# A change to a kernel

A Trainium2 kernel in Tile. Each change is traced through the code before it is run; then its result is given, and at the end why.

## The inputs

From the reference program:

~~~python
D_MODEL = 1024
BATCH = 1
SEQ = 512
DEPTH = 1
CHUNK = 64
HEAD_DIM = 64
N_HEADS_FOX = 8
N_HEADS_CHUNK = 8
WIDTH_FOX = N_HEADS_FOX * HEAD_DIM
WIDTH_CHUNK = N_HEADS_CHUNK * HEAD_DIM
LEFT_CHUNKS = 8
BAND_CHUNKS = LEFT_CHUNKS + 1
REL_CLIP = 128
Q_BLOCK = 128
D_FF = 2816
CONV_WIDTH = 3
LN_EPS = 1e-5
N_MOD = 6
PROJ_SIZES = (WIDTH_FOX, WIDTH_FOX, WIDTH_FOX, N_HEADS_FOX,
              WIDTH_CHUNK, WIDTH_CHUNK, WIDTH_CHUNK, D_MODEL, D_MODEL)
PROJ_COLS = sum(PROJ_SIZES)
N_META = 16
EPS = 1e-6
ATT_HEADS = 8
ATT_KV_HEADS = 2
ATT_HEAD_DIM = 64
WINDOW = 128
WINDOW_CHUNKS = WINDOW // CHUNK
GLA_HEADS = 4
GLA_DK = 64
GLA_DV = 128
GLA_GATE_RANK = 16
GLA_GATE_TEMP = 16.0
ATT_Q = ATT_HEADS * ATT_HEAD_DIM
ATT_KV = ATT_KV_HEADS * ATT_HEAD_DIM
GLA_QK = GLA_HEADS * GLA_DK
GLA_V = GLA_HEADS * GLA_DV
SPLITS = (ATT_Q, ATT_KV, ATT_KV, GLA_QK, GLA_QK, GLA_V, GLA_V, GLA_GATE_RANK, D_MODEL, D_MODEL)
_drawn_inputs = setup_inputs
def setup_inputs(seed=0):
    out = dict(first_inputs(seed))
    for name, value in second_inputs(seed + 1).items():
        if name != "x":
            out[name + "_2"] = value
    return out
def setup_inputs(seed=0):
    import zlib
    import numpy as np
    out = dict(_drawn_inputs(seed))
    spreads = {}
    factors = {'rel_bias': 4.532,
     'conv_b': 8.0,
     'b_ada': 5.327,
     'ln1_b': 4.207,
     'ln2_b': 4.463,
     'ffn1_norm_2': 5.965,
     'mix_norm_2': 4.459,
     'gla_gate_b_2': 4.647,
     'gla_out_norm_2': 23.419,
     'att_sinks_2': 64.0,
     'ffn2_norm_2': 21.76}
    for name, (base, spread) in spreads.items():
        noise = np.random.default_rng([zlib.crc32(name.encode()), seed]).standard_normal(out[name].shape)
        drawn = base * np.exp(spread * noise) if base else spread * noise
        out[name] = __import__('jax').numpy.asarray(drawn.astype(out[name].dtype))
    for name, factor in factors.items():
        out[name] = (out[name] * factor).astype(out[name].dtype)
    return out
~~~

## The kernel

This version passes the check below. Parts that the changes do not touch are left out, as marked.

~~~python
from contextlib import ExitStack
from collections import deque
import concourse.bass as bass
import concourse.tile as tile
from concourse import mybir
from concourse._compat import with_exitstack
F32 = mybir.dt.float32
F32R = mybir.dt.float32r
BF16 = mybir.dt.bfloat16
I32 = mybir.dt.int32
AF = mybir.ActivationFunctionType
ALU = mybir.AluOpType
AX = mybir.AxisListType
PSUM = bass.MemoryType.PSUM
P = 128
S = 512
D = 1024
KD = D // P
DFF = 2816
NM = 16
T2 = S + NM
# ... lines 22 to 40 left out
ROWS = {"b_f": (0, 8), "sinks": (8, 8), "ln1_g": (16, D), "ln1_b": (16 + D, D),
# ... lines 42 to 52 left out
):
    nc = tc.nc
    V, A, G, PE, SP = nc.vector, nc.scalar, nc.gpsimd, nc.tensor, nc.sync
    const = ctx.enter_context(tc.tile_pool(name="const", bufs=1))
# ... lines 57 to 59 left out
    wp = ctx.enter_context(tc.tile_pool(name="wp", bufs=1))
# ... lines 61 to 63 left out
    pp = ctx.enter_context(tc.tile_pool(name="pp", bufs=1, space=PSUM))
    ctr = [0]
    def nm(p):
        ctr[0] += 1
        return f"{p}{ctr[0]}"
    def bank(dt=F32):
        return pp.tile([P, 512], dt, name=nm("ps"), tag="ps", bufs=8)
    NACT = 56
    def act(dt=F32):
        return ap_.tile([P, SLOT], dt, name=nm("a"), tag="a", bufs=NACT)
    def tmp(dt=F32):
        return tp.tile([P, SLOT], dt, name=nm("t"), tag="t", bufs=5)
    def ptile():
        return act()
    def small(n, tag=None, bufs=4):
        return sp_.tile([P, n], F32, name=nm("s"), tag=tag or f"s{n}", bufs=bufs)
    col_sb = const.tile([P, NCOLS], F32, name="col_sb")
    ident = const.tile([P, P], F32, name="ident")
    ones = const.tile([P, P], F32, name="ones")
# ... lines 83 to 87 left out
    ident16 = const.tile([P, P], BF16, name="ident16")
    mask16 = const.tile([P, P], BF16, name="mask16")
    mhalf = const.tile([P, 4], F32, name="mhalf")
    bf_bc = const.tile([P, 8], F32, name="bf_bc")
    sink_bc = const.tile([P, 8], F32, name="sink_bc")
    glaw_sb = const.tile([33, 256], F32, name="glaw_sb")
    cond = const.tile([P, 8], F32, name="cond")
    modc = const.tile([P, 4, 8], F32, name="modc")
    metaT = const.tile([P, KD * NM], F32, name="metaT")
    meta_sb = const.tile([NM, D], F32, name="meta_sb")
    def col(name, i=0, n=1):
        o, _ = COLS[name]
        return col_sb[:, o + i:o + i + n]
    def row_bc(name, c0, n):
        o, _ = ROWS[name]
        return rows[0:1, o + c0:o + c0 + n].partition_broadcast(P)
    WQ = []
    def wadd(parts, sz, fn=None):
        WQ.append((parts, sz, fn))
    w_state = {"dma": 0, "split": 0, "use": 0, "pool": 0}
    w_raw, w_h, w_l = {}, {}, {}
# ... lines 109 to 114 stand in the diff
            t = wp.tile([P, WSZ], F32, name=nm("wr"), tag="wr", bufs=RAWB)
            for fn in WQ[i][0]:
# ... lines 117 to 123 stand in the diff
        _, n, fn = WQ[i]
        if fn is not None:
            fn(raw)
        else:
            h = wp.tile([P, WSZ], F32R, name=nm("wh"), tag="wh", bufs=HLB)
# ... lines 129 to 134 stand in the diff
        w_dma(i + 1 + RAWB)
    def w_special(n):
        while n and WQ[w_state["split"]][2] is not None:
            w_split_one()
            n -= 1
    def w_next():
        while WQ[w_state["use"]][2] is not None:
            if w_state["use"] >= w_state["split"]:
                w_split_one()
            w_state["use"] += 1
        while w_state["split"] <= w_state["use"]:
            w_split_one()
        i = w_state["use"]
        w_state["use"] += 1
        return w_h.pop(i), w_l.pop(i)
    def w_ahead(held=1):
        while w_state["split"] < len(WQ):
            ahead = sum(1 for i in range(w_state["use"], w_state["split"]) if WQ[i][2] is None)
            if ahead >= HLB - held and WQ[w_state["split"]][2] is None:
                break
            w_split_one()
    def load_kn(src, r0, nk, c0, n, k_off=0, c_off=0, stride=None):
        stride = stride or n
        def fn(t):
            dst = t[:, :].rearrange("p (a) -> p a")[:, k_off * stride:(k_off + nk) * stride]
            dst = dst.rearrange("p (k n) -> p k n", n=stride)[:, :, c_off:c_off + n]
            SP.dma_start(out=dst, in_=src[r0:r0 + nk * P, c0:c0 + n].rearrange("(k p) n -> p k n", p=P))
        return fn
    def add_cols(src, c0, n, nk=KD):
        step_ = WSZ // nk // P * P if n >= P else n
        for c in range(c0, c0 + n, step_):
            m = min(step_, c0 + n - c)
            wadd([load_kn(src, 0, nk, c, m)], nk * m)
    def add_tok(src, c0, n, nk=KD):
# ... lines 169 to 182 left out
        for _ in range(ngroups):
            for k in range(k0, k0 + nk):
                wadd([load_kn(src, k * P, 1, 0, D)], D)
    ada_raw, ada_acc = {}, {}
    def ada1_sum(kt, i, t):
        v = t[:, :1024].rearrange("p (k n) -> p k n", n=256)
        ada_raw[kt, i] = v
        for k in range(4 * i, 4 * i + 4):
            if k < PE_ADA(kt):
                continue
            if i == 0 and k < PE_ADA(kt) + 2:
                if kt not in ada_acc:
                    ada_acc[kt] = act()
                V.tensor_scalar(out=ada_acc[kt][:, (k % 2) * 256:(k % 2 + 1) * 256], in0=v[:, k % 4],
                                scalar1=cond[:, k:k + 1], scalar2=None, op0=ALU.mult)
            else:
# ... lines 199 to 206 stand in the diff
                SP.dma_start(out=t[:, :1024].rearrange("p (k a n) -> p k a n", a=2, n=P),
                             in_=w_ada1[kt, i])
            return fn
        for i in range(2):
            wadd([ld(i)], 1024, lambda t, kt=kt, i=i: ada1_sum(kt, i, t))
    for kt in range(KD):
# ... lines 213 to 215 left out
    def mod_entries(which):
        for b in range(2):
            for i in range(4):
                wadd([load_kn(w_ada, i * 256, 2, which * D + b * 512, 512)], 1024,
                     lambda t, which=which, b=b, i=i: gemv(which, b, i, t))
                MODQ.append(WQ.pop())
    def take_mod(n=1):
        for _ in range(n):
            if MODQ:
                WQ.append(MODQ.popleft())
    for which in (3, 4, 2, 5):
        mod_entries(which)
    add_cols(w_in, 768, 256)
    take_mod(2)
    add_tok(w_in, 1024, 260)
    add_tok(w_in, 1284, 260)
    for c0 in range(1544, 4104, 256):
        if 2568 <= c0 < 3080:
            add_tok(w_in, c0, 256)
        else:
            add_cols(w_in, c0, 256)
        take_mod(2)
    add_cols(w_br_fox, 0, D, 4)
    for c0 in range(4104, 5128, 256):
        add_cols(w_in, c0, 256)
        take_mod(2 if c0 < 4360 else 0)
    add_cols(w_br_chunk, 0, D, 4)
    add_down(w_out, 0, 8, 2)
    for hf in range(2):
        for m in range(HALF):
            c0 = (hf * HALF + m) * P
            add_pair(w_up, c0, w_up, DFF + c0)
            if hf == 0 and m >= 5:
                take_mod(2)
        add_down(w_down, hf * HALF * P // P, HALF, 2)
    for hf in range(2):
# ... lines 252 to 254 left out
        for c0 in range(0, D, 128):
# ... lines 256 to 258 left out
    for c0 in range(0, 2304, 256):
        add_cols(w_in2, c0, 256)
    add_cols(w_in2, 2304, 16)
    for c0 in range(2320, 3344, 256):
        add_cols(w_in2, c0, 256)
    for c0 in range(0, D, 256):
        add_att(w_br_att, c0, 256)
    for c0 in range(3344, 4368, 256):
# ... lines 267 to 269 left out
    for hf in range(2):
        for m in range(HALF):
            c0 = (hf * HALF + m) * P
            add_pair(f2_gate, c0, f2_up, c0)
        add_down(f2_down, hf * HALF, HALF, 2)
    def kview(t, nk, n):
# ... lines 276 to 298 stand in the diff
    def tm(o, h, l, xs, K, k0, t0, start, stop):
        mm3(o, lambda k: xs[0][k0 + k][:, t0:t0 + P], lambda k: xs[1][k0 + k][:, t0:t0 + P],
            lambda k: h[:, k, :], lambda k: l[:, k, :], K, start, stop)
    def split_sb(src, h, l):
        A.copy(h, src)
        V.tensor_tensor(out=l, in0=src, in1=h.bitcast(F32), op=ALU.subtract)
    def transpose(o, i, k=P):
        PE.transpose(o, i, ident[:k, :k])
# ... lines 307 to 311 left out
        V.bn_aggr(out=mv, in_=st[:, :12].rearrange("p (a b) -> p a b", b=6))
        r = small(2, "lr", 6)
        V.tensor_scalar(out=r[:, 1:2], in0=mv[:, 1:2], scalar1=LN_EPS, scalar2=None, op0=ALU.add)
# ... lines 315 to 318 left out
        V.scalar_tensor_tensor(out=r[:, 1:2], in0=mv[:, 0:1], scalar=-1.0, in1=r[:, 0:1],
                               op0=ALU.mult, op1=ALU.mult)
    def ln_apply(dst, src, rm, eng=None):
# ... lines 322 to 325 left out
        A.activation(out=dst, in_=src, func=AF.Identity, bias=r[:, 1:2], scale=r[:, 0:1])
# ... lines 327 to 340 left out
        for _ in range(3):
# ... lines 342 to 346 left out
    def mod_cols(which, bname, slot, plus):
        a = mod_acc.pop(which)
        ps = bank()
        for m in range(8):
            PE.matmul(ps[:, m:m + 1], a[m // 4][:, (m % 4) * P:(m % 4 + 1) * P], ones[:, 0:1],
# ... lines 352 to 358 stand in the diff
            SP.dma_start(out=t[:, :512], in_=row_bc(bname, i * 512, 512))
            ps = bank()
# ... lines 361 to 371 stand in the diff
            A.copy(pt[:, :nblk * P], ps[:, :nblk * P])
            pts.append(pt)
        yield
        for b in range(nblk):
            for hh in range(2):
                PE.matmul(oT[hh * 64:(hh + 1) * 64, qc:qc + P], vs[b][:, vcols[hh]:vcols[hh] + 64],
                          pts[hh][:, b * P:(b + 1) * P], start=(b == 0), stop=(b == nblk - 1))
    def pipeline(units, lag=2):
        live = []
        units = iter(units)
        more = True
        while more or live:
            u = next(units, None) if more else None
            more = more and u is not None
            if u is not None:
                live.append([0, u])
            for e in list(live):
                if e[0] in (0, lag, lag + 1):
                    if next(e[1], "end") == "end":
                        live.remove(e)
                e[0] += 1
            yield
# ... lines 394 to 400 left out
    def stack_q(dst, src, b0):
        o0 = 64 - b0
        A.copy(dst[b0:b0 + 64, :S], src[b0:b0 + 64, :S])
        V.tensor_tensor(out=dst[o0:o0 + 64, :S], in0=src[b0:b0 + 64, :S], in1=dst[b0:b0 + 64, :S].bitcast(F32),
                        op=ALU.subtract)
    def pair_units(qsrc, ksrc, vs, load_bias, out_, causal, nxt=None):
        ops = {}
        def build(j):
            kb = act(F32R)
            bs = [load_bias(2 * j + hh) for hh in range(2)]
            ops[j] = []
            yield
            for hh in range(2):
                b0, o0 = hh * 64, 64 - hh * 64
                qs, ka = act(F32R), act(F32R)
                stack_q(qs, qsrc[j], b0)
                A.copy(ka[b0:b0 + 64, :S], ksrc[j][b0:b0 + 64, :S])
# ... lines 418 to 420 left out
                ops[j].append((qs, ka, kb, bs[hh]))
                yield
        def unit(j, qi, oTs, ahead):
            w = (qi + 1) * P
            wide = max(w, 256)
            qcol = slice(qi * P, (qi + 1) * P)
            mx = small(2, "nmx", 6)
            sm = small(2, "sm", 6)
            p_ = []
# ... lines 430 to 436 stand in the diff
                    PE.matmul(s[:, w - P:w], ident16, mask16, start=False, stop=True)
                p = ptile()
                o = mx[:, hh:hh + 1]
                V.tensor_tensor_reduce(out=p[:, :w], in0=s[:, :w], in1=bias(w), scale=1.0, scalar=-3.0e38,
                                       op0=ALU.add, op1=ALU.max, accum_out=o)
                V.tensor_scalar(out=o, in0=o, scalar1=-1.0, scalar2=None, op0=ALU.mult)
                A.activation(out=p[:, :w], in_=p[:, :w], func=AF.Exp, bias=o, scale=1.0,
                             accum_out=sm[:, hh:hh + 1])
                p_.append(p)
            V.reciprocal(out=sm, in_=sm)
            for hh in range(2):
                V.tensor_scalar(out=p_[hh][:, :w], in0=p_[hh][:, :w], scalar1=sm[:, hh:hh + 1], scalar2=None,
                                op0=ALU.mult)
            if ahead and qi:
# ... lines 451 to 457 stand in the diff
        def gen():
            for j in range(4):
                oTs = []
                ahead = build(j + 1) if j < 3 else nxt() if nxt else None
                for qi in range(4):
                    yield unit(j, qi, oTs, ahead)
# ... lines 464 to 497 left out
    with tc.manual_schedule():
        xt = []
        for tt in range(4):
# ... lines 501 to 512 left out
        A.activation(out=cond, in_=col("c", 0, 8), func=AF.Silu)
        warm = bank()
        for _ in range(WARM):
            PE.matmul(warm[:, 0:P], ones, ones, start=True, stop=True)
        lr = []
        for tt in range(4):
# ... lines 519 to 523 left out
        hH, hL = {}, {}
        acc6 = [bank() for _ in range(6)]
        w6 = {}
        def shift(kt):
            av = ada_acc.pop(kt)
            psT = bank()
            for tt in range(4):
                transpose(psT[:, tt * P:(tt + 1) * P], xt[tt][kt // 4][:, (kt % 4) * P:(kt % 4 + 1) * P])
            psc = bank()
            for a in range(2):
# ... lines 534 to 570 stand in the diff
                PE.matmul(acc6[m], h[:, m * P:(m + 1) * P], hL[kt][:, :S], start=False, stop=False)
                PE.matmul(acc6[m], l[:, m * P:(m + 1) * P], hH[kt][:, :S], start=False, stop=(kt == KD - 1))
        hx = (hH, hL)
        for t, nm_ in ((bf_bc, "b_f"), (sink_bc, "sinks")):
            SP.dma_start(out=t, in_=row_bc(nm_, 0, 8))
        SP.dma_start(out=meta_sb, in_=meta)
        V.memset(glaw_sb, 0.0)
        SP.dma_start(out=glaw_sb[0:16, :], in_=glaw[0:16, :])
        SP.dma_start(out=glaw_sb[32:33, :], in_=glaw[16:17, :])
        V.tensor_copy(ident16, ident)
        G.affine_select(out=mask16, in_=zero, pattern=[[-1, P]], compare_op=ALU.is_ge, fill=NEG, base=0,
                        channel_multiplier=1)
        G.affine_select(out=tri, in_=ones, pattern=[[1, P]], compare_op=ALU.is_ge, fill=0.0, base=0,
# ... lines 584 to 591 left out
        def keep(dst, m, ps, scale):
            t = act()
            A.activation(out=t[:, :S], in_=ps, func=AF.Copy, scale=scale)
            dst[m] = t
        def tile_of(xs, t0=0, n=S):
            h, l = w_next()
            w_ahead()
            ps = bank()
# ... lines 600 to 615 stand in the diff
            keep(ka, m, acc6[4 + m], 1.0)
        for m in range(2):
            keep(ka, 2 + m, tile_of(hx), 1.0)
        va = [act() for _ in range(4)]
        fz = small(32, "fz", 1)
# ... lines 621 to 627 left out
        e_, u_, d_, q_, l_ = (small(32, f"f{i}", 1) for i in range(5))
        V.scalar_tensor_tensor(out=e_, in0=fz, scalar=-1.0, in1=fz, op0=ALU.mult, op1=ALU.max)
        A.activation(out=e_, in_=e_, func=AF.Exp, scale=-1.0)
        V.tensor_scalar(out=u_, in0=e_, scalar1=1.0, scalar2=None, op0=ALU.add)
        A.activation(out=l_, in_=u_, func=AF.Ln)
        V.tensor_scalar(out=d_, in0=u_, scalar1=-1.0, scalar2=None, op0=ALU.add)
        V.tensor_scalar(out=q_, in0=d_, scalar1=0.0, scalar2=None, op0=ALU.is_equal)
        V.tensor_scalar(out=d_, in0=d_, scalar1=1e-30, scalar2=None, op0=ALU.max)
        V.reciprocal(out=d_, in_=d_)
        V.tensor_tensor(out=d_, in0=d_, in1=e_, op=ALU.mult)
        V.tensor_tensor(out=l_, in0=l_, in1=d_, op=ALU.mult)
        V.tensor_tensor(out=q_, in0=q_, in1=e_, op=ALU.mult)
        V.tensor_tensor(out=l_, in0=l_, in1=q_, op=ALU.add)
        V.scalar_tensor_tensor(out=l_, in0=fz, scalar=0.0, in1=l_, op0=ALU.min, op1=ALU.subtract)
# ... lines 642 to 654 left out
        def chunk_bias(h):
            t = act()
            SP.dma_start(out=t[:, :S], in_=cbias[h])
            return lambda w: t[:, S - w:S]
        qc, kc, oa, oc, oaH, oaL, ocH, ocL = {}, {}, {}, {}, {}, {}, {}, {}
        vc = [None] * 4
        def mixers():
            build_c, units_c = pair_units(qc, kc, vc, chunk_bias, oc, False)
# ... lines 663 to 668 stand in the diff
        for m in range(8):
            ps = tile_of(hx)
            t = act()
            A.activation(out=t[:, :S], in_=ps, func=AF.Copy, scale=0.125 if m < 4 else 1.0)
            (qc if m < 4 else kc)[m % 4] = t
            if m == 0:
# ... lines 675 to 680 stand in the diff
            vc[tt] = act()
        def vc_evac(c0):
            def ev(tt, ps):
                A.copy(vc[tt][:, c0:c0 + 256], ps[:, :256])
            return ev
        tok_cols(256, vc_evac(0))
# ... lines 687 to 693 stand in the diff
        def gate_stage(dst, hook=None):
# ... lines 695 to 708 stand in the diff
                w_ahead()
                hv, lv = kview(h, 4, 256), kview(l, 4, 256)
                for m in range(2):
                    ps = bank()
                    fm(ps, hv, lv, m * P, xs, 4, 0, S)
                    evac(ci * 2 + m, ps)
                    if m % every == every - 1:
                        step()
# ... lines 717 to 738 stand in the diff
            lnr[n_] = [act(), act()]
            for i in range(2):
                SP.dma_start(out=lnr[n_][i][:, :512], in_=row_bc(n_, i * 512, 512))
        x1 = {}
        for tt in range(4):
# ... lines 744 to 780 left out
        def h2_evac(k, t0, ps):
# ... lines 782 to 784 left out
            t = tmp()
            A.activation(out=t[:, :256], in_=ps, func=AF.Identity, bias=modc[:, 2, k:k + 1], scale=modc[:, 3, k:k + 1])
# ... lines 787 to 789 left out
        def norm_done(chain, src, evac):
# ... lines 791 to 797 stand in the diff
            return done
# ... lines 799 to 812 left out
        def ffn_pairs(xs, ranges, evac, first=0, second_ready=None):
            if first:
# ... lines 815 to 817 left out
                for e in range(2 * first):
# ... lines 819 to 821 left out
                    c0, n, _ = ranges[0]
# ... lines 823 to 826 left out
                for e in range(2 * first):
                    w, ps = held[e]
                    c0, n, _ = ranges[1]
# ... lines 830 to 833 left out
            for m in range(first, HALF):
                pss = []
# ... lines 836 to 856 left out
        def conv_evac(hf):
            def ev(m, pss):
                ts = []
                for w in range(2):
                    ps = pss[w][-1]
                    ci = hf * HALF + m + 22 * w
                    t = tmp()
                    A.activation(out=t[:, :S], in_=ps, func=AF.Identity, bias=col("conv_b", ci), scale=col("conv_w2", ci))
                    V.scalar_tensor_tensor(out=t[:, 1:S], in0=ps[:, 0:S - 1], scalar=col("conv_w1", ci), in1=t[:, 1:S],
                                           op0=ALU.mult, op1=ALU.add)
                    V.scalar_tensor_tensor(out=t[:, 2:S], in0=ps[:, 0:S - 2], scalar=col("conv_w0", ci), in1=t[:, 2:S],
                                           op0=ALU.mult, op1=ALU.add)
                    ts.append(t)
                dH[m] = act(F32R)
                dL[m] = act(F32R)
                A.activation(out=ts[0][:, :S], in_=ts[0][:, :S], func=AF.Silu)
                mid_store(m, ts[0][:, :S], ts[1][:, :S], 0, S)
# ... lines 874 to 876 left out
        def half_done(gi, tt, ps):
            for i in range(2):
                t = tmp()
                V.tensor_tensor(out=t[:, :512], in0=ps[i], in1=g2r[i][:, :512], op=ALU.mult)
                V.scalar_tensor_tensor(out=x1[tt][i][:, :512], in0=x1[tt][i][:, :512], scalar=ALPHA,
                                       in1=t[:, :512], op0=ALU.mult, op1=ALU.add)
        tokmm((dH, dL), HALF, GRP, half_done)
        ffn_pairs((uH, uL), R1, conv_evac(1))
        hT = {}
        uH, uL = {}, {}
        ssq = act()
        def feed(k, c0, n, gname):
            a = hT[k][:, c0:c0 + n]
            A.activation(out=uH[k][:, c0:c0 + n], in_=a, func=AF.Copy, scale=col(gname, k))
            V.scalar_tensor_tensor(out=uL[k][:, c0:c0 + n], in0=a, scalar=col(gname, k),
# ... lines 892 to 894 left out
            else:
                t = tmp()
                G.tensor_tensor(out=t[:, :n], in0=a, in1=a, op=ALU.mult)
                G.tensor_tensor(out=ssq[:, c0:c0 + n], in0=ssq[:, c0:c0 + n], in1=t[:, :n], op=ALU.add)
        def hT_evac(k, t0, ps):
            if t0 == 0:
                hT[k] = act()
                uH[k] = act(F32R)
                uL[k] = act(F32R)
                if k == 0:
                    psm = bank()
                    for k_ in range(KD):
                        transpose(psm[:, k_ * NM:(k_ + 1) * NM], meta_sb[:, k_ * P:(k_ + 1) * P], NM)
                    A.copy(metaT, psm[:, :KD * NM])
                V.tensor_copy(hT[k][:, 0:NM], metaT[:, k * NM:(k + 1) * NM])
            if k % 2:
                A.activation(out=hT[k][:, NM + t0:NM + t0 + 256], in_=ps, func=AF.Identity, bias=col("ln2_b", k),
                             scale=col("ln2_g", k))
            else:
                V.tensor_scalar(out=hT[k][:, NM + t0:NM + t0 + 256], in0=ps, scalar1=col("ln2_g", k),
                                scalar2=col("ln2_b", k), op0=ALU.mult, op1=ALU.add)
# ... lines 916 to 949 left out
        def swi_evac(ranges):
            def ev(m, pss):
                if rbc[0] is None:
                    make_rbc(ranges[0][0])
                dH[m] = act(F32R)
                dL[m] = act(F32R)
                g, u = tmp(), tmp()
                for i, (c0, n, _) in enumerate(ranges):
                    for t, p in ((g, pss[0][i]), (u, pss[1][i])):
                        V.tensor_tensor(out=t[:, c0:c0 + n], in0=p, in1=rbc[0][:, c0:c0 + n], op=ALU.mult)
                lo = ranges[0][0]
                n = T2 - lo
                A.activation(out=g[:, lo:T2], in_=g[:, lo:T2], func=AF.Silu)
                mid_store(m, g[:, lo:T2], u[:, lo:T2], lo, n)
            return ev
        for hf in range(2):
# ... lines 966 to 990 left out
        hT = {}
        def proj(ncols, evac, with_meta):
            for m in range((ncols + P - 1) // P):
                h, l = w_next()
                w_ahead()
                mc = min(P, ncols)
                hv, lv = kview(h, 8, mc), kview(l, 8, mc)
                rr = R2 if with_meta else R3
                for c0, nn, _ in rr:
                    ps = bank()
                    mm3(ps[:mc, :nn], lambda k: hv[:, k, :], lambda k: lv[:, k, :],
                        lambda k: uH[k][:, c0:c0 + nn], lambda k: uL[k][:, c0:c0 + nn], KD)
                    if rbc[0] is None:
                        make_rbc(0)
                    evac(m, c0, nn, ps[:mc, :nn])
                step()
        gq, gk, gvh, sgr = [], [], [], []
        qst = {}
        def scaled(dst, dlo, mul):
            def ev(m, c0, n, ps):
                if c0 in (0, NM):
                    dst.append(act())
                o = dst[-1][:, c0 - dlo:c0 - dlo + n]
                if mul == 1.0:
                    V.tensor_tensor(out=o, in0=ps, in1=rbc[0][:, c0:c0 + n], op=ALU.mult)
                else:
                    V.scalar_tensor_tensor(out=o, in0=ps, scalar=mul, in1=rbc[0][:, c0:c0 + n],
                                           op0=ALU.mult, op1=ALU.mult)
            return ev
# ... lines 1020 to 1046 left out
        ps = bank()
        for tt in range(4):
# ... lines 1049 to 1051 left out
        ps = bank()
# ... lines 1053 to 1057 left out
        def win_units():
            def unit(pr, qt, oTs):
# ... lines 1060 to 1069 left out
                mx = small(4, "wmx")
                sm = small(4, "wsm")
                p_ = []
                for a, (i, g) in enumerate(heads):
# ... lines 1074 to 1080 stand in the diff
                    p = ptile()
                    V.tensor_tensor_reduce(out=p[:, 0:wd], in0=s[:, 0:wd], in1=wb[i, g][:, b_0:b_0 + wd],
                                           scale=1.0, scalar=sink_bc[:, hd:hd + 1], op0=ALU.add, op1=ALU.max,
                                           accum_out=mx[:, a:a + 1])
                    V.tensor_scalar(out=mx[:, a:a + 1], in0=mx[:, a:a + 1], scalar1=-1.0, scalar2=None, op0=ALU.mult)
                    A.activation(out=p[:, 0:wd], in_=p[:, 0:wd], func=AF.Exp, bias=mx[:, a:a + 1], scale=1.0,
# ... lines 1087 to 1092 left out
                V.tensor_tensor(out=sm, in0=sm, in1=se, op=ALU.add)
# ... lines 1094 to 1096 left out
                                    scalar2=None, op0=ALU.mult)
                yield
# ... lines 1099 to 1105 stand in the diff
                            transpose(ps[:, e * 256:e * 256 + 128], p_[a][:, c_p:c_p + P])
                        transpose(ps[:, e * 256 + 128:e * 256 + 256], p_[a][:, c_o:c_o + P])
                    if qt:
                        A.copy(pt[:, :512], ps)
                    else:
# ... lines 1111 to 1124 stand in the diff
                    for si, kind in enumerate(seq):
                        for g in range(2):
# ... lines 1127 to 1134 left out
                            PE.matmul(o[g * 64:(g + 1) * 64, qt * P:(qt + 1) * P], lhs, rhs,
                                      start=(si == 0), stop=(si == len(seq) - 1))
                if qt == 3:
# ... lines 1138 to 1152 stand in the diff
                ps = bank()
                if b < 2:
                    for j in range(2):
                        t0 = NM + (2 * b + j) * P
                        PE.matmul(ps[:, j * 256:(j + 1) * 256], glT[0:33, t0:t0 + P], glaw_sb, start=True, stop=True)
                else:
                    PE.matmul(ps[0:NM, 0:256], glT[0:33, 0:NM], glaw_sb, start=True, stop=True)
                z, e = act(), tmp()
                z_, e_ = z[0:rows_, :n], e[0:rows_, :n]
# ... lines 1162 to 1171 stand in the diff
                def lsv(tt):
                    c = (tt % 2) * 256 + f * P
                    return ls[tt // 2][:, c:c + P]
                ps = bank()
# ... lines 1176 to 1235 left out
            for tt in range(4):
# ... lines 1237 to 1276 left out
                yield
                ps = bank()
                for i in range(4):
# ... lines 1280 to 1292 stand in the diff
            ps = bank()
            for tt in range(4):
                transpose(ps[:, tt * P:(tt + 1) * P], gvt[m][:, NM + tt * P:NM + (tt + 1) * P])
            t = act()
            A.copy(t[:, :S], ps)
            gvh.append(t)
            ps = bank()
            transpose(ps[0:NM, 0:P], gvt[m][:, 0:NM])
            A.copy(gvm[0:NM, m * P:(m + 1) * P], ps[0:NM, 0:P])
        proj(512, scaled(gvt, 0, 1.0), True)
# ... lines 1303 to 1309 stand in the diff
        G.memset(glT[0:33, :T2], 0.0)
        G.memset(glT[32:33, :T2], 1.0)
# ... lines 1312 to 1328 stand in the diff
            hT[m] = act()
            SP.dma_start(out=hT[m][:, NM:T2], in_=hsave[m])
        uH, uL = {}, {}
        ssq = act()
# ... lines 1333 to 1339 stand in the diff
        ht = {}
# ... lines 1341 to 1372 left out
        for hf in range(2):
# ... lines 1374 to 1383 left out
def kernel(**inputs):
# ... lines 1385 to 1393 left out
    parts = {
# ... lines 1395 to 1435 left out
    for name, v in arrs:
        v = np.ascontiguousarray(v)
        arrays[f"in_{name}_dram"] = v
        args.append(nc.dram_tensor(f"in_{name}_dram", v.shape, mybir.dt.from_np(v.dtype), kind="ExternalInput").ap())
    args.append(nc.dram_tensor("out_0_dram", (1, S, D), F32, kind="ExternalOutput").ap())
# ... lines 1441 to 1444 left out
~~~

## The check

Each version is built for the chip and then run in the instruction-level simulator with its race detector on. The run must end, and the outputs must be finite and agree with the reference within bounds. A version can fail by a data race, a semaphore race, a deadlock, NaN or inf, wrong values, a read of memory that it has not written, or a refusal by the build. The simulator fills memory that was never written with NaN and refuses most reads of bytes that still belong to an earlier tile. Tile gives a tile its slot at its first write; tiles of one tag take their slots in the order in which the code first writes them, while other ready work may be reordered; a deadlock over slots is found when the kernel is built.

## Change 1, to the kernel above

~~~diff
--- before.py
+++ after.py
@@ -109,6 +109,7 @@
     RAWB, HLB = 5, 5
     WSZ = 1056
     WARM = 18
+    PACE1, PACE2 = 9600, 12000
     def w_dma(limit):
         while w_state["dma"] < min(len(WQ), limit):
             i = w_state["dma"]
@@ -117,7 +118,7 @@
                 fn(t)
             w_raw[i] = t
             w_state["dma"] += 1
-    def w_split_one():
+    def w_split_one(between=None):
         i = w_state["split"]
         w_dma(i + 1)
         raw = w_raw.pop(i)
@@ -129,6 +130,8 @@
             l = wp.tile([P, WSZ], F32R, name=nm("wl"), tag="wl", bufs=HLB)
             A.copy(h[:, :n], raw[:, :n])
             e = G if i % 4 < w_state["pool"] else V
+            if between:
+                between()
             e.tensor_tensor(out=l[:, :n], in0=raw[:, :n], in1=h[:, :n].bitcast(F32), op=ALU.subtract)
             w_h[i], w_l[i] = h, l
         w_state["split"] += 1
@@ -199,8 +202,11 @@
                 o = ada_acc[kt][:, (k % 2) * 256:(k % 2 + 1) * 256]
                 V.scalar_tensor_tensor(out=o, in0=v[:, k % 4], scalar=cond[:, k:k + 1], in1=o, op0=ALU.mult,
                                        op1=ALU.add)
+        if i:
+            o = ada_acc[kt]
+            V.tensor_tensor(out=o[:, :256], in0=o[:, :256], in1=o[:, 256:512], op=ALU.add)
     def PE_ADA(kt):
-        return 2 if kt < 1 else 1
+        return 2 if kt < 1 else 0
     def ada1_entry(kt):
         def ld(i):
             def fn(t):
@@ -276,23 +282,33 @@
         return t[:, :nk * n].rearrange("p (k n) -> p k n", n=n)
     fill = deque()
     par = []
-    def step(n=1):
-        for _ in range(n):
-            for g in list(par):
-                if next(g, "end") == "end":
-                    par.remove(g)
-            while fill:
-                if next(fill[0], "end") != "end":
-                    break
-                fill.popleft()
+    def piece():
+        for g in list(par):
+            if next(g, "end") == "end":
+                par.remove(g)
+        while fill:
+            if next(fill[0], "end") != "end":
+                break
+            fill.popleft()
+    pace = {"every": 0, "sum": 0}
+    def paced(every):
+        pace["every"], pace["sum"] = every, 0
+    def step():
+        if not pace["every"]:
+            piece()
     def drain():
         while fill or par:
-            step()
+            piece()
     def mm3(o, wH, wL, xH, xL, K, start=True, stop=True):
         for k in range(K):
             PE.matmul(o, wH(k), xH(k), start=(start and k == 0), stop=False)
             PE.matmul(o, wH(k), xL(k), start=False, stop=False)
             PE.matmul(o, wL(k), xH(k), start=False, stop=(stop and k == K - 1))
+            if pace["every"]:
+                pace["sum"] += 3 * o.shape[-1]
+                if pace["sum"] >= pace["every"]:
+                    pace["sum"] -= pace["every"]
+                    piece()
     def fm(o, h, l, c0, xs, K, t0, n, k0=0, start=True, stop=True):
         mm3(o, lambda k: h[:, k, c0:c0 + P], lambda k: l[:, k, c0:c0 + P],
             lambda k: xs[0][k0 + k][:, t0:t0 + n], lambda k: xs[1][k0 + k][:, t0:t0 + n], K, start, stop)
@@ -352,7 +368,7 @@
                       start=True, stop=True)
         V.scalar_tensor_tensor(out=modc[:, slot], in0=ps[:, 0:8], scalar=plus, in1=col(bname, 0, 8),
                                op0=ALU.add, op1=ALU.add)
-    def mod_row(which, bname):
+    def mod_row(which, bname, mul=None):
         a = mod_acc.pop(which)
         for i in range(2):
             t = tmp()
@@ -361,11 +377,17 @@
             PE.matmul(ps, ones, a[i][:, :512], start=True, stop=True)
             V.scalar_tensor_tensor(out=a[i][:, :512], in0=t[:, :512], scalar=1.0, in1=ps, op0=ALU.add,
                                    op1=ALU.add)
+            if mul:
+                V.tensor_scalar(out=a[i][:, :512], in0=a[i][:, :512], scalar1=mul, scalar2=None, op0=ALU.mult)
         return a
+    kept = {}
+    def keep_banks():
+        for k_ in "sto":
+            kept[k_] = [bank(), bank()]
     def attn_tail(oT, pair_p, nblk, vs, vcols, qc):
         pts = []
         for hh in range(2):
-            ps = bank()
+            ps = kept["t"][hh]
             for b in range(nblk):
                 transpose(ps[:, b * P:(b + 1) * P], pair_p[hh][:, b * P:(b + 1) * P])
             pt = ptile()
@@ -430,7 +452,7 @@
             for hh in range(2):
                 qs, ka, kb, bias = ops[j][hh]
                 b0 = hh * 64
-                s = bank()
+                s = kept["s"][hh]
                 PE.matmul(s[:, :wide], qs[:, qcol], ka[:, :wide], start=True, stop=False)
                 PE.matmul(s[:, :wide], qs[b0:b0 + 64, qcol], kb[b0:b0 + 64, :wide], start=False, stop=not causal)
                 if causal:
@@ -451,7 +473,7 @@
                 next(ahead)
             yield
             if qi == 0:
-                oTs.append(bank())
+                oTs.append(kept["o"][j % 2])
             yield from attn_tail(oTs[0], p_, qi + 1, vs, [(2 * j) * 64, (2 * j + 1) * 64], qi * P)
             if qi == 3:
                 o_keep(oTs[0], out_, j)
@@ -534,37 +556,37 @@
                 for k in range(PE_ADA(kt)):
                     PE.matmul(psc[:, a:a + 1], ada_raw[kt, k // 4][:, k % 4, a * P:(a + 1) * P], cond[:, k:k + 1],
                               start=(k == 0), stop=False)
-                for i in range(2):
-                    PE.matmul(psc[:, a:a + 1], av[:, i * 256 + a * P:i * 256 + (a + 1) * P], ones[:, 0:1],
-                              start=False, stop=(i == 1))
+                PE.matmul(psc[:, a:a + 1], av[:, a * P:(a + 1) * P], ones[:, 0:1], start=(PE_ADA(kt) == 0), stop=True)
             V.tensor_tensor(out=modc[:, 0, kt:kt + 1], in0=psc[:, 0:1], in1=col("b_sh1", kt), op=ALU.add)
             V.scalar_tensor_tensor(out=modc[:, 1, kt:kt + 1], in0=psc[:, 1:2], scalar=1.0, in1=col("b_sc1", kt),
                                    op0=ALU.add, op1=ALU.add)
             hf = tmp()
             A.activation(out=hf[:, :S], in_=psT, func=AF.Identity, bias=modc[:, 0, kt:kt + 1],
                          scale=modc[:, 1, kt:kt + 1])
+            hH[kt] = act(F32R)
+            A.copy(hH[kt][:, :S], hf[:, :S])
             return hf
         def parts(kt, hf):
-            hH[kt] = act(F32R)
             hL[kt] = act(F32R)
-            V.tensor_copy(hH[kt][:, :S], hf[:, :S])
             V.tensor_tensor(out=hL[kt][:, :S], in0=hf[:, :S], in1=hH[kt][:, :S].bitcast(F32), op=ALU.subtract)
         w6[0] = w_next()
-        hf = shift(0)
+        r = [shift(0)]
         w_special(1)
-        parts(0, hf)
+        parts(0, r.pop())
         w6[1] = w_next()
         for kt in range(KD):
             h, l = w6.pop(kt)
             for m in range(6):
                 if m == 1 and kt + 1 < KD:
                     w_special(2)
-                    hf = shift(kt + 1)
                     if kt + 2 < KD:
+                        w_split_one(lambda: r.append(shift(kt + 1)))
                         w6[kt + 2] = w_next()
                     else:
+                        r.append(shift(kt + 1))
+                    parts(kt + 1, r.pop())
+                    if kt + 2 == KD:
                         w_ahead(2)
-                    parts(kt + 1, hf)
                 elif m == 1:
                     w_ahead(1)
                 PE.matmul(acc6[m], h[:, m * P:(m + 1) * P], hH[kt][:, :S], start=(kt == 0), stop=False)
@@ -600,16 +622,16 @@
             fm(ps[:, :n], kview(h, 8, P), kview(l, 8, P), 0, xs, KD, t0, n)
             return ps
         def tok_cols(n, evac):
-            pss = [bank() for _ in range(4)]
-            for e in range(2):
-                h, l = w_next()
-                w_ahead()
-                for tt in range(4):
-                    tm(pss[tt][:, :n], kview(h, 4, n), kview(l, 4, n), hx, 4, 4 * e, tt * P, e == 0, e == 1)
-                    if e == 1:
-                        evac(tt, pss[tt])
-                    if tt % 2:
-                        step()
+            w = [w_next()]
+            w_ahead(1)
+            w.append(w_next())
+            w_ahead(2)
+            for tt in range(4):
+                ps = bank()
+                for e in range(2):
+                    tm(ps[:, :n], kview(w[e][0], 4, n), kview(w[e][1], 4, n), hx, 4, 4 * e, tt * P, e == 0, e == 1)
+                evac(tt, ps)
+                step()
         for m in range(4):
             keep(qa, m, acc6[m], 0.125)
         for m in range(2):
@@ -663,6 +685,7 @@
             build_f, units_f = pair_units(qa, ka, va, fox_bias, oa, True, lambda: build_c(0))
             for _ in build_f(0):
                 pass
+            keep_banks()
             yield iter(())
             yield from units_f
             yield from units_c
@@ -675,6 +698,7 @@
                 f_rows()
             elif m == 1:
                 fill.append(pipeline(mixers()))
+                paced(PACE1)
             else:
                 step()
         for tt in range(4):
@@ -687,7 +711,7 @@
         tok_cols(256, vc_evac(256))
         def ready(o, n, oH, oL):
             while n and len(o) < n:
-                step()
+                piece()
             for j in sorted(o):
                 if j not in oH:
                     o_split(o, j, oH, oL)
@@ -695,14 +719,11 @@
             for m in range(8):
                 ps = tile_of(hx)
                 t = act()
-                A.copy(t[:, :S], ps)
+                A.activation(out=t[:, :S], in_=ps, func=AF.Tanh, scale=0.5)
                 dst.append(t)
                 step()
                 if hook and m == 6:
                     hook()
-        def sigmoids(ts):
-            for t in ts:
-                A.activation(out=t[:, :S], in_=t[:, :S], func=AF.Sigmoid)
         def branch(xs, evac, every=1):
             for ci in range(4):
                 h, l = w_next()
@@ -717,22 +738,22 @@
         ga, gb = [], []
         gate_stage(ga, lambda: ready(oa, 0, oaH, oaL))
         ready(oa, 4, oaH, oaL)
-        sigmoids(ga)
         def br_first(m, ps):
-            V.tensor_tensor(out=ga[m][:, :S], in0=ps, in1=ga[m][:, :S], op=ALU.mult)
+            V.scalar_tensor_tensor(out=ga[m][:, :S], in0=ga[m][:, :S], scalar=1.0, in1=ps, op0=ALU.add, op1=ALU.mult)
         branch((oaH, oaL), br_first, 2)
         gate_stage(gb, lambda: ready(oc, 0, ocH, ocL))
         ready(oc, 4, ocH, ocL)
         drain()
-        sigmoids(gb)
+        paced(0)
+        kept.clear()
         mH, mL = {}, {}
         def br_second(m, ps):
-            V.tensor_tensor(out=gb[m][:, :S], in0=ps, in1=gb[m][:, :S], op=ALU.mult)
+            V.scalar_tensor_tensor(out=gb[m][:, :S], in0=gb[m][:, :S], scalar=1.0, in1=ps, op0=ALU.add, op1=ALU.mult)
             V.tensor_tensor(out=gb[m][:, :S], in0=gb[m][:, :S], in1=ga[m][:, :S], op=ALU.add)
             mH[m] = act(F32R)
             mL[m] = act(F32R)
             split_sb(gb[m][:, :S], mH[m][:, :S], mL[m][:, :S])
-        g1r = mod_row(2, "b_g1")
+        g1r = mod_row(2, "b_g1", 0.5)
         branch((ocH, ocL), br_second)
         lnr = {}
         for n_ in ("ln1_g", "ln1_b"):
@@ -791,7 +812,7 @@
             def done(gi, tt, ps):
                 if tt == 2:
                     while par:
-                        step()
+                        piece()
                     fill.append(flips(0, src, evac))
                 par.append(chain(tt, ps))
                 step()
@@ -1074,7 +1095,7 @@
                     hd = g * 4 + i
                     b0 = (hd % 2) * 64
                     qcol = slice(qt * P, (qt + 1) * P)
-                    s = bank()
+                    s = kept["s"][a % 2]
                     PE.matmul(s[:, 0:272], qst[hd][:, qcol], kaw[g][:, w0:w0 + 272], start=True, stop=False)
                     PE.matmul(s[:, 0:272], qst[hd][b0:b0 + 64, qcol], kbw[g][b0:b0 + 64, w0:w0 + 272],
                               start=False, stop=True)
@@ -1099,7 +1120,7 @@
                 pts = []
                 for gp in range(2):
                     pt = ptile()
-                    ps = bank()
+                    ps = kept["t"][gp]
                     for e in range(2):
                         a = gp * 2 + e
                         if qt:
@@ -1111,14 +1132,14 @@
                         A.copy(pt[:, :512].rearrange("p (e b q) -> p e b q", e=2, b=2)[:, :, 1],
                                ps.rearrange("p (e b q) -> p e b q", e=2, b=2)[:, :, 1])
                     pts.append(pt)
-                psm_ = bank()
+                psm_ = kept["t"][0]
                 for a in range(4):
                     transpose(psm_[0:NM, a * P:(a + 1) * P], p_[a][:, c_m:c_m + NM])
                 ptm = tmp()
                 V.tensor_copy(ptm[0:NM, :512], psm_[0:NM, :])
                 yield
                 if qt == 0:
-                    oTs.extend([bank(), bank()])
+                    oTs.extend(kept["o"])
                 for e in range(2):
                     o = oTs[e]
                     seq = (["p"] if qt else []) + ["o", "m"]
@@ -1138,15 +1159,18 @@
                     for e in range(2):
                         i = 2 * pr + e
                         o_keep(oTs[e], ow, i)
+            keep_banks()
             for pr in range(2):
                 oTs = []
                 for qt in range(4):
                     yield unit(pr, qt, oTs)
         ybH, ybL = {}, {}
+        gnorm = small(1, "gnorm", 1)
+        V.tensor_scalar(out=gnorm, in0=col("gla_out_norm"), scalar1=0.5, scalar2=None, op0=ALU.mult)
         gvm = act()
         glT = act()
         def gla():
-            ls = []
+            ls, es = [], []
             for b in range(3):
                 n = 512 if b < 2 else 256
                 rows_ = P if b < 2 else NM
@@ -1162,10 +1186,13 @@
                 A.copy(z_, ps[0:rows_, :n])
                 V.scalar_tensor_tensor(out=e_, in0=z_, scalar=-1.0, in1=z_, op0=ALU.mult, op1=ALU.max)
                 A.activation(out=e_, in_=e_, func=AF.Exp, scale=-1.0)
+                ls.append(z)
+                es.append((z_, e_))
+                yield
+            for z_, e_ in es:
                 A.activation(out=e_, in_=e_, func=AF.Ln, bias=1.0)
                 V.scalar_tensor_tensor(out=z_, in0=z_, scalar=0.0, in1=e_, op0=ALU.min, op1=ALU.subtract)
-                ls.append(z)
-                yield
+            yield
             qe, ke, kd, dec = [], [], [], []
             kdm = small(256, "kdm", 1)
             for f in range(2):
@@ -1280,13 +1307,14 @@
                     transpose(ps[:, i * P:(i + 1) * P], t[:, i * P:(i + 1) * P])
                 for i in range(4):
                     o = sgr[2 * (i % 2) + i // 2][:, tt * P:(tt + 1) * P]
-                    V.scalar_tensor_tensor(out=o, in0=ps[:, i * P:(i + 1) * P], scalar=col("gla_out_norm"), in1=o,
+                    V.scalar_tensor_tensor(out=o, in0=ps[:, i * P:(i + 1) * P], scalar=gnorm, in1=o,
                                            op0=ALU.mult, op1=ALU.mult)
             for hd in range(4):
                 ybH[hd] = act(F32R)
                 ybL[hd] = act(F32R)
                 split_sb(sgr[hd][:, :S], ybH[hd][:, :S], ybL[hd][:, :S])
         fill.append(pipeline(win_units(), 1))
+        paced(PACE2)
         proj(256, scaled(gk, 0, 1.0), True)
         gvt = []
         def gv_flip(m):
@@ -1303,7 +1331,9 @@
         def gr_ev(m, c0, n, ps):
             t = act()
             V.tensor_tensor(out=t[:, :S], in0=ps, in1=rbc[0][:, c0:c0 + n], op=ALU.mult)
-            A.activation(out=t[:, :S], in_=t[:, :S], func=AF.Silu)
+            e = tmp()
+            A.activation(out=e[:, :S], in_=t[:, :S], func=AF.Tanh, scale=0.5)
+            V.scalar_tensor_tensor(out=t[:, :S], in0=e[:, :S], scalar=1.0, in1=t[:, :S], op0=ALU.add, op1=ALU.mult)
             sgr.append(t)
             gv_flip(m)
         proj(512, gr_ev, False)
@@ -1312,17 +1342,25 @@
         def gl_ev(m, c0, n, ps):
             V.tensor_tensor(out=glT[0:16, c0:c0 + n], in0=ps, in1=rbc[0][0:16, c0:c0 + n], op=ALU.mult)
         proj(16, gl_ev, True)
-        fill.append(gla())
+        def gla_alone():
+            kept.clear()
+            yield from gla()
+        fill.append(gla_alone())
         ga, gb = [], []
+        def gate_ev(dst):
+            sc = scaled(dst, NM, 1.0)
+            def ev(m, c0, n, ps):
+                sc(m, c0, n, ps)
+                A.activation(out=dst[-1][:, :S], in_=dst[-1][:, :S], func=AF.Tanh, scale=0.5)
+            return ev
         for _ in range(4):
-            proj(256, scaled(ga, NM, 1.0), False)
+            proj(256, gate_ev(ga), False)
         ready(ow, 4, oH2, oL2)
-        sigmoids(ga)
         branch((oH2, oL2), br_first)
         for _ in range(4):
-            proj(256, scaled(gb, NM, 1.0), False)
+            proj(256, gate_ev(gb), False)
         drain()
-        sigmoids(gb)
+        paced(0)
         mH, mL = {}, {}
         branch((ybH, ybL), br_second)
         for m in range(KD):
@@ -1333,7 +1371,8 @@
         rbc[0] = None
         for m in range(KD):
             ps = tile_of((mH, mL))
-            V.tensor_tensor(out=hT[m][:, NM:T2], in0=ps, in1=hT[m][:, NM:T2], op=ALU.add)
+            V.scalar_tensor_tensor(out=hT[m][:, NM:T2], in0=ps, scalar=0.5, in1=hT[m][:, NM:T2], op0=ALU.mult,
+                                   op1=ALU.add)
             uH[m] = act(F32R)
             uL[m] = act(F32R)
             feed(m, NM, S, "ffn2_norm")
~~~

### Trace

**1. Hunks in order.**
- `PACE1`, `PACE2`: constants.
- `w_split_one(between)`: a callback between `A.copy(h)` and the subtract into `l`.
- `ada1_sum`: folds `ada_acc[kt][:, 256:512]` into `[:, :256]` at `i == 1`; `PE_ADA` becomes 0 for kt ≥ 1.
- `piece`/`paced`/`step`: `mm3` advances generators by column count.
- `mod_row(mul)`; `keep_banks` takes six tiles of tag "ps" (bufs 8).
- `attn_tail`, `unit`: use `kept["t"]`, `kept["s"]`, `kept["o"]`.
- `shift`/`parts`: one ones-matmul; `hH` written on ScalarE; loop reordered.
- `tok_cols`: two weights held, one bank per tt.
- `mixers`, `ready`, gates: `keep_banks()`, `paced`, Tanh for Sigmoid, factor 0.5 on `g1r`.
- `win_units`: kept banks; new `gnorm`.
- `gla`: Ln moved to a second loop; `e` tiles (tag "t", bufs 5) live longer.
- `gr_ev`, `gate_ev`, final residual: Tanh forms, factor 0.5; `gla_alone`.

**2. Ada sums.** For kt = 1, `PE_ADA` = 0. At i = 0, k = 0 writes columns 0:256 and k = 1 writes 256:512; k = 2..7 accumulate. At i = 1 the fold follows k = 7. For kt = 0, k = 2 and 3 initialise, k = 4..7 accumulate, then the fold. Both halves are written before the fold reads them.

In `shift(0)`, column a gets two `cond` matmuls (start at k = 0), then the ones-matmul without start. Column 0 finishes before column 1's start clears the bank's bits, and the data stays. For kt ≥ 1 a single matmul has start and stop. The sums match the old ones.

**3. Prologue queue.** Does `w_split_one(lambda ...)` land on an entry without `fn`, so that `between` runs? `shift(0)` pops `ada_acc[0]` straight after `w_next()`, and `w_special(1)` follows. That fits A00, A01, W0, then A10, A11, W1, A20, A21, W2, with one extra offset possible; the ordering lines 213 to 215 are left out. `w_special(n)` stops at a plain entry. The old code ran `w_special(2)` and then `w_next()` for kt + 2, so the next split is W(kt+2). A special entry there would make `r.pop()` raise. The fold for kt + 1 must precede `shift(kt + 1)`: A(kt+1,1) was split by `w6[kt+1] = w_next()` or by `w_special(2)`, as the old sum also required.

Slots of "wh": W(kt), W(kt+1), W(kt+2) make 3 of 5. At kt = 6, `w_ahead(2)` allows 3 ahead with W6 and W7 held, so 5. `hH[kt+1]` is now written in `shift` before `parts` reads it. Banks: `acc6` 6, `psT`, `psc` give 8, unchanged.

**4. `tok_cols`.** After the first `w_next`, `w_ahead(1)` gives 4 ahead plus 1 held. The second `w_next` gives 3 ahead plus 2 held; `w_ahead(2)` stops at 3. The total is 5 = HLB. One bank is live per tt, which fits two free slots.

**5. Bank count, first attention.** `keep_banks()` runs on the first `piece()` after m == 1, inside `mm3` of a later `tile_of`. Each k adds 1536; 7 × 1536 = 10752 ≥ 9600, so it fires at k = 6 of m = 2, with that `ps` already written. Kept tiles take slots at first write and stay until their last reader. Six kept plus the open `mm3` bank make 7; one slot remains for anything inside a piece. Special entries (`gemv`) run from `w_ahead`, before `bank()`. `branch` and `tile_of` hold one bank each. `mod_row` comes after `kept.clear()` and `drain()`. The bodies of `o_keep` and `gemv` are left out.

**6. Reuse of kept banks.** `s` is read by `tensor_tensor_reduce` before the first yield, so the next unit's start matmul follows it as a tracked overwrite. In `pipeline` with lag 2, stages run at ages 0, 2, 3. The transposes into `kept["t"][hh]` and their `A.copy` share one stage. `oT` for j uses `kept["o"][j % 2]`; qi = 3's last stage does `o_keep` in the same stage, long before j + 2 begins. On moving from fox j = 3 (bank 1) to chunk j = 0 (bank 0) no overlap arises. Each PV group sits whole within a stage, so no foreign start splits it. Interleaved pieces write other banks than the open `mm3` group.

**7. Window units, lag 1.** Stages run at ages 0, 1, 2. Can pr = 1's writes to `kept["o"]` precede `o_keep` of pr = 0? Unit (0,3) starts at tick T and ends at T + 2 with `o_keep`. Unit (1,0) starts at T + 1 and writes `oTs` at T + 3. The copy is traced first. `psm_ = kept["t"][0]` is written after `A.copy(pt, ps)` of gp = 0, and read by VectorE only in rows 0:16, all 512 columns written by four transposes. For qt = 0 the copy reads only block 1, which was written. `kept["s"][a % 2]` is read before head a + 2 overwrites it.

**8. Slots of "t" in `gla`.** Now e0, e1, e2 stay live across pieces until the Ln loop. Which `tmp()` writes fall between? `gla_alone` runs only after the window pipeline ends. The main stream is then `gate_ev(ga)` or later: `scaled` uses `act`, no `tmp`. `gr_ev`'s new `tmp` precedes `fill.append(gla_alone())`. `ready` calls `o_split`, whose body is left out; a transient tile leaves 4 of 5 live. Readers of e are traced in the fourth piece, with no slot cycle on the printed lines.

Banks in `gla`: the kept tiles' last readers are already traced, so all but the open `mm3` bank are free. One piece now fires per 12000 columns, 7.8 k-steps, close to one per `proj` tile.

**9. Data readiness under pacing.** Chunk units read `qc`, `kc`, `vc` at trace time. `build_c(0)` runs ahead during fox j = 3, about piece 14. Pieces by the end of m = 7: 6 × 12288 / 9600 ≈ 7. Each `tok_cols` adds 4 × 8 × 768 = 24576, about 2.5 pieces; total about 12. `qc`, `kc` are complete, and chunk PV starts near piece 20, after `vc` is full. In the second half `gla` needs `gk`, `gvh`, `sgr`, `glT`, all traced before it is appended.

**10. Arithmetic.** (1 + tanh(x/2)) = 2·sigmoid(x), so both branch terms double. In the first layer `g1r` × 0.5 cancels after `w_out`; the use of `g1r` is in left-out lines. In the second layer the residual takes `scalar=0.5`. `gr_ev` gives 2·silu, cancelled by `gnorm` = 0.5 × `gla_out_norm`, written before `gla`. The Trainium skill, "ScalarE: Activation LUTs", lists Tanh with a 4 ULP budget. For very negative x the absolute error of 1 + tanh is near 1e-7, negligible. Each new `scalar_tensor_tensor` has at most one PSUM input, within the one-input limit in the Trainium skill, "PSUM — Partial Sum Buffer". `gnorm` adds a padded small tile.

**11. Forecast.** No printed line yields a certain fault. The residual risks are slot pressure: "ps" at 7 of 8 during attention, and "a" (56) under a slower attention pace, a total that cannot be formed here. The riskiest new access is pr = 1 rewriting `kept["o"]`, closed by `o_keep(oTs[e], ow, i)` one tick earlier. The version is expected to pass.

Verdict before the run: it passes the check (chance of passing: 62 in 100).

### Result

The version deadlocked.

~~~text
DeadlockException: Deadlock detected!
Tile a505_2733 (needed by I-2734, InstActivation from kernel.py::722) is waiting for a slot of tag 'a' of pool 'ap' (bufs=56); all of that tag's slots are held by a102_511, a104_516, a113_565, a115_570, a119_602, a120_604, a218_1186, a231_1248, a278_1490, a294_1573, a295_1575, a296_1576, a297_1577, a298_1578, a362_2014, a363_2015, a385_2134, a401_2217, a415_2292, a42_239, a430_2369, a447_2465, a448_2466, a449_2468, a450_2473, a45_248, a462_2530, a463_2531, a464_2546, a475_2594, a476_2595, a477_2613, a478_2615, a479_2616, a480_2619, a481_2620, a482_2623, a483_2624, a484_2627, a485_2628, a494_26 [cut]
Tile wr508_2739 (needed by I-2740, InstDMACopy from kernel.py::164) is waiting for a slot of tag 'wr' of pool 'wp' (bufs=5); all of that tag's slots are held by wr420_2306, wr433_2375, wr453_2479, wr467_2552, wr488_2635.
Tile ps510_2755 (needed by I-2756, InstMatmult from kernel.py::304) is waiting for a slot of tag 'ps' of pool 'pp' (bufs=8); all of that tag's slots are held by ps212_1177, ps213_1178, ps214_1179, ps215_1180, ps216_1181, ps217_1182, ps489_2637, ps509_2741.
If the tiles on a line above must be live at the same time, raise bufs= for their tag or give some of them another tag.
  line 1480, in kernel: with tile.TileContext(nc) as tc:
~~~

## Trying a fix

Tile a505 is the Tanh output of line 722 in `gate_stage`: `ga[7]`, since the pairs a478 to a485 are the splits of `oa` made by the hook at m == 6. All 56 slots of tag "a" are held; that list is cut. Columns to this point are 6 × 12288 + 2 × 24576 + 8 × 12288 = 221184, so `PACE1` = 9600 has fired 23 pieces. Piece 23 starts chunk unit (1,1), whose `next(ahead)` adds two bias tiles.

The count, taking one likely `gemv` pair: `hx` 16, chunk q/k 4, `vc` 4, `ga` 7, splits 8, that pair 2, operands 7, biases 2, p and transposes 6, making 56. The Tanh blocks ps489, ps509 takes the last bank beside the six of `keep_banks`, and ps510 stops TensorE before piece 24 frees slots. Waiting wr508 follows.

That six-bank reservation removed the run-ahead. The repair tried here is to lower the peak also during `branch`, where unit (1,2) adds three more: build the next operands once the old ones are dead.

~~~diff
--- before.py
+++ after.py
@@ -470,6 +470,7 @@
                 V.tensor_scalar(out=p_[hh][:, :w], in0=p_[hh][:, :w], scalar1=sm[:, hh:hh + 1], scalar2=None,
                                 op0=ALU.mult)
-            if ahead and qi:
-                next(ahead)
+            if ahead and qi == 3:
+                for _ in range(3):
+                    next(ahead)
             yield
             if qi == 0:
~~~

At qi = 3 the old operands have had their last reads before seven new ones are written, so two sets no longer overlap. `ga[7]` then needs 55 slots; in `branch`, piece 24 reaches exactly 56 with `oc[0]`, and later pieces stay within that. Each build yields three times, so no StopIteration follows. The margin is nil at that point, and the second half, under `PACE2`, may hide its own slot fault behind left-out lines. Chance of passing: 62 in 100.

The patched version passed the check.

The pass confirms that building the next operands at qi = 3 clears the deadlock, and that the feared slot fault in the second half does not occur; the patched version was not run on a chip. The counts of 55 and 56 slots were not measured and rest partly on the left-out bodies of `o_split`, `o_keep` and `gemv`. The try's sentence that the reservation removed the run-ahead is too strong: `ps509` was written while `ps489` waited, so one bank of it remained, and the patch leaves the reservation as it is. The patch cures the fault for the check. It gives up building the next pair over three units.

## Why change 1 failed

The deciding rule comes from the message: a first write waits while every slot of its tag is held, and the build refuses the order when the releases lie behind that wait. Before the change, 6 + 8 + 7 = 21 steps preceded `ga[7]`, so the next pair's biases came later, during `branch`. Attention also took its banks from the rotation, so TensorE likely had room to run on to the readers that free slots.

On a chip. The build stops while the instructions are being ordered, so no program exists and nothing reaches a chip.

The trace in hindsight. No step added up tag "a". Step 11 named it as a residual risk and left it: "'a' (56) under a slower attention pace, a total that cannot be formed here". The pace is faster in the gate stage: each `tile_of` adds 12288 columns, 1.28 pieces against one `step()` before. Step 9 stopped counting at about 12 pieces; carried on through `gate_stage(ga, ...)`, the count puts the start of the next `build` just after the hook split `oa` into eight tiles. The printed lines, with two tiles for each split by the left-out `o_split`, give 54 held slots plus `ga[7]` there, before any accumulator from left-out lines: too thin a margin to forecast a pass.

Step 5's "one slot remains" allowed for one open bank beside the kept six. It did not ask what happens when that bank's evacuation is itself waiting and the next tile takes the last one. Step 11's "riskiest" access, the rewriting of `kept["o"]`, was not the fault, and the patched version passes with it unchanged.

To carry over. When a change re-paces generators interleaved with a main stream, recount how many pieces have run at each point where long-lived tiles pile up, and add up the live tiles of the shared tag there against `bufs`. A sum above `bufs` only makes a write wait; it is a deadlock when the releases lie behind that wait. If banks are also pinned, check that the piece that would free a slot can still get past the next bank allocation.
